# Branch-projection PSUM bank assignment, and the placement of the prompt cross-attention scores among the projection units

A Trainium2 kernel in raw Bass, reviewed for correctness before it was run.

## The reference

~~~python
import math
import jax, jax.numpy as jnp
from jax import lax
import numpy as np
D_MODEL = 1024
BATCH = 1
SEQ = 256
DEPTH = 2
DEC_BATCH = 8
DEC_SEQ = 8
PAST_LEN = 2048
PAGE_SIZE = 128
GLA_HEADS = 4
GLA_DK = D_MODEL // 16
GLA_DV = D_MODEL // 8
GLA_LOWRANK = 16
GLA_TAU = 16.0
RET_HEADS = 4
RET_DK = D_MODEL // 16
RET_DV = D_MODEL // 8
ROPE_BASE = 10000.0
MIX_CHUNK = 32
XA_HEADS = 4
XA_DH = D_MODEL // 8
MEM_LEN = 256
D_FF = ((8 * D_MODEL // 3 + 255) // 256) * 256
CONV_W = 3
NORM_EPS = 1e-6
N_BRANCH = 3
SPLIT_SIZES = (GLA_HEADS * GLA_DK, GLA_HEADS * GLA_DK, GLA_HEADS * GLA_DV, GLA_HEADS * GLA_DV, GLA_LOWRANK,
               RET_HEADS * RET_DK, RET_HEADS * RET_DK, RET_HEADS * RET_DV, RET_HEADS * RET_DV,
               XA_HEADS * XA_DH, N_BRANCH * D_MODEL)
IN_COLS = sum(SPLIT_SIZES)
kernel_name = 'gla_retnet_memxattn_convffn_step'
def rms_norm(x, g, eps=NORM_EPS):
    xf = x.astype(jnp.float32)
    y = xf * lax.rsqrt(jnp.mean(xf * xf, axis=-1, keepdims=True) + eps)
    return (y * g.astype(jnp.float32)).astype(x.dtype)
def head_group_norm(x, g, eps=1e-5):
    xf = x.astype(jnp.float32)
    mu = jnp.mean(xf, axis=-1, keepdims=True)
    xc = xf - mu
    var = jnp.mean(xc * xc, axis=-1, keepdims=True)
    return (xc * lax.rsqrt(var + eps) * g.astype(jnp.float32)).astype(x.dtype)
def rope(x, pos):
    half = x.shape[-1] // 2
    inv = ROPE_BASE ** (-jnp.arange(half, dtype=jnp.float32) / half)
    ang = pos.astype(jnp.float32)[:, None] * inv[None, :]
    cos = jnp.cos(ang)[None, :, None, :]
    sin = jnp.sin(ang)[None, :, None, :]
    xf = x.astype(jnp.float32)
    x1, x2 = xf[..., :half], xf[..., half:]
    return jnp.concatenate([x1 * cos - x2 * sin, x1 * sin + x2 * cos], axis=-1).astype(x.dtype)
def chunked_gated_linear_attention(q, k, v, log_a, s0, chunk):
    B, L, H, K = q.shape
    V = v.shape[-1]
    n = L // chunk
    def blocks(t):
        return jnp.moveaxis(t.astype(jnp.float32).reshape(B, n, chunk, H, t.shape[-1]), 1, 0)
    causal = jnp.tril(jnp.ones((chunk, chunk), dtype=bool))
    def step(S, inp):
        qc, kc, vc, lc = inp
        b = jnp.cumsum(lc, axis=1)
        b_last = b[:, -1]
        q_dec = qc * jnp.exp(b)
        k_dec = kc * jnp.exp(-b)
        k_end = kc * jnp.exp(b_last[:, None] - b)
        scores = jnp.where(causal, jnp.einsum('bthk,bshk->bhts', q_dec, k_dec), 0.0)
        o = jnp.einsum('bthk,bhkv->bthv', q_dec, S) + jnp.einsum('bhts,bshv->bthv', scores, vc)
        S = jnp.exp(b_last)[..., None] * S + jnp.einsum('bshk,bshv->bhkv', k_end, vc)
        return S, o
    S, o = lax.scan(step, s0.astype(jnp.float32), (blocks(q), blocks(k), blocks(v), blocks(log_a)))
    o = jnp.moveaxis(o, 0, 1).reshape(B, L, H, V)
    return o.astype(v.dtype), S.astype(s0.dtype)
def memory_kv(mem, g, w_mem_kv):
    B, M, _ = mem.shape
    kv = rms_norm(mem, g) @ w_mem_kv
    k, v = jnp.split(kv, 2, axis=-1)
    return k.reshape(B, M, XA_HEADS, XA_DH), v.reshape(B, M, XA_HEADS, XA_DH)
def memory_attention(q, mem_k, mem_v):
    s = jnp.einsum('blhd,bmhd->bhlm', q, mem_k).astype(jnp.float32) * (XA_DH ** -0.5)
    p = jax.nn.softmax(s, axis=-1).astype(mem_v.dtype)
    return jnp.einsum('bhlm,bmhd->blhd', p, mem_v)
def layer(x, pos, s_gla, s_ret, conv_buf, mem_k, mem_v, p):
    B, L, D = x.shape
    chunk = math.gcd(L, MIX_CHUNK)
    h = rms_norm(x, p['norm1_g'])
    proj = h @ p['w_in']
    split_at = np.cumsum(SPLIT_SIZES)[:-1].tolist()
    gq, gk, gv, gr, ga, rq, rk, rv, rg, xq, gates = jnp.split(proj, split_at, axis=-1)
    log_a = jax.nn.log_sigmoid((ga @ p['gla_a_up'] + p['gla_a_b']).astype(jnp.float32)) / GLA_TAU
    o_gla, s_gla_new = chunked_gated_linear_attention(
        gq.reshape(B, L, GLA_HEADS, GLA_DK) * (GLA_DK ** -0.5),
        gk.reshape(B, L, GLA_HEADS, GLA_DK),
        gv.reshape(B, L, GLA_HEADS, GLA_DV),
        log_a.reshape(B, L, GLA_HEADS, GLA_DK), s_gla, chunk)
    o_gla = rms_norm(o_gla, p['gla_onorm_g'].reshape(GLA_HEADS, GLA_DV)).reshape(B, L, -1) * jax.nn.silu(gr)
    ret_log_decay = jnp.log(1.0 - 2.0 ** (-5.0 - jnp.arange(RET_HEADS, dtype=jnp.float32)))
    log_g = jnp.broadcast_to(ret_log_decay[None, None, :, None], (B, L, RET_HEADS, RET_DK))
    o_ret, s_ret_new = chunked_gated_linear_attention(
        rope(rq.reshape(B, L, RET_HEADS, RET_DK), pos),
        rope(rk.reshape(B, L, RET_HEADS, RET_DK), pos) * (RET_DK ** -0.5),
        rv.reshape(B, L, RET_HEADS, RET_DV), log_g, s_ret, chunk)
    o_ret = head_group_norm(o_ret, p['ret_gnorm_g'].reshape(RET_HEADS, RET_DV)).reshape(B, L, -1) * jax.nn.silu(rg)
    o_xa = memory_attention(xq.reshape(B, L, XA_HEADS, XA_DH), mem_k, mem_v).reshape(B, L, -1)
    gate = jax.nn.sigmoid((gates + p['b_gate']).astype(jnp.float32)).astype(x.dtype).reshape(B, L, N_BRANCH, D)
    merged = (gate[:, :, 0] * (o_gla @ p['w_br_gla'])
              + gate[:, :, 1] * (o_ret @ p['w_br_ret'])
              + gate[:, :, 2] * (o_xa @ p['w_br_xa']))
    x = x + merged @ p['w_out']
    h2 = rms_norm(x, p['norm2_g'])
    a, b = jnp.split(h2 @ p['w_up'], 2, axis=-1)
    a_seq = jnp.concatenate([conv_buf.astype(a.dtype), a], axis=1)
    conv_w = p['conv_w']
    c = p['conv_b'] + sum(a_seq[:, j:j + L] * conv_w[j] for j in range(CONV_W))
    x = x + (jax.nn.gelu(c) * b) @ p['w_down']
    new_buf = a_seq[:, a_seq.shape[1] - (CONV_W - 1):]
    return x, s_gla_new, s_ret_new, new_buf
def setup_inputs(seed: int = 0) -> dict:
    key = jax.random.key(seed)
    ks = jax.random.split(key, 32)
    f32 = jnp.float32
    def nrm(k, shape, scale):
        return jax.random.normal(k, shape, f32) * scale
    def gain(k, shape):
        return 1.0 + 0.02 * jax.random.normal(k, shape, f32)
    return {
        'x_prompt': nrm(ks[0], (BATCH, SEQ, D_MODEL), 1.0),
        'x_sample': nrm(ks[1], (DEC_BATCH, DEC_SEQ, D_MODEL), 1.0),
        'mem_prompt': nrm(ks[2], (BATCH, MEM_LEN, D_MODEL), 1.0),
        'state_gla': nrm(ks[3], (DEPTH, DEC_BATCH, GLA_HEADS, GLA_DK, GLA_DV), 1.0),
        'state_ret': nrm(ks[4], (DEPTH, DEC_BATCH, RET_HEADS, RET_DK, RET_DV), 1.0),
        'state_ffn_conv': nrm(ks[5], (DEPTH, DEC_BATCH, CONV_W - 1, D_FF), 1.0),
        'cache_mem_k': nrm(ks[6], (DEPTH, DEC_BATCH, MEM_LEN, XA_HEADS, XA_DH), 1.0),
        'cache_mem_v': nrm(ks[7], (DEPTH, DEC_BATCH, MEM_LEN, XA_HEADS, XA_DH), 1.0),
        'norm1_g': gain(ks[8], (DEPTH, D_MODEL)),
        'w_in': nrm(ks[9], (DEPTH, D_MODEL, IN_COLS), D_MODEL ** -0.5),
        'gla_a_up': nrm(ks[10], (DEPTH, GLA_LOWRANK, GLA_HEADS * GLA_DK), GLA_LOWRANK ** -0.5),
        'gla_a_b': nrm(ks[11], (DEPTH, GLA_HEADS * GLA_DK), 0.1),
        'gla_onorm_g': gain(ks[12], (DEPTH, GLA_HEADS * GLA_DV)),
        'ret_gnorm_g': gain(ks[13], (DEPTH, RET_HEADS * RET_DV)),
        'mem_norm_g': gain(ks[14], (DEPTH, D_MODEL)),
        'w_mem_kv': nrm(ks[15], (DEPTH, D_MODEL, 2 * XA_HEADS * XA_DH), D_MODEL ** -0.5),
        'w_br_gla': nrm(ks[16], (DEPTH, GLA_HEADS * GLA_DV, D_MODEL), (GLA_HEADS * GLA_DV) ** -0.5),
        'w_br_ret': nrm(ks[17], (DEPTH, RET_HEADS * RET_DV, D_MODEL), (RET_HEADS * RET_DV) ** -0.5),
        'w_br_xa': nrm(ks[18], (DEPTH, XA_HEADS * XA_DH, D_MODEL), (XA_HEADS * XA_DH) ** -0.5),
        'b_gate': nrm(ks[19], (DEPTH, N_BRANCH * D_MODEL), 0.02),
        'w_out': nrm(ks[20], (DEPTH, D_MODEL, D_MODEL), D_MODEL ** -0.5),
        'norm2_g': gain(ks[21], (DEPTH, D_MODEL)),
        'w_up': nrm(ks[22], (DEPTH, D_MODEL, 2 * D_FF), D_MODEL ** -0.5),
        'conv_w': nrm(ks[23], (DEPTH, CONV_W, D_FF), CONV_W ** -0.5),
        'conv_b': nrm(ks[24], (DEPTH, D_FF), 0.02),
        'w_down': nrm(ks[25], (DEPTH, D_FF, D_MODEL), D_FF ** -0.5),
        'final_g': gain(ks[26], (D_MODEL,)),
    }
def reference(x_prompt, x_sample, mem_prompt, state_gla, state_ret, state_ffn_conv, cache_mem_k, cache_mem_v,
              norm1_g, w_in, gla_a_up, gla_a_b, gla_onorm_g, ret_gnorm_g, mem_norm_g, w_mem_kv,
              w_br_gla, w_br_ret, w_br_xa, b_gate, w_out, norm2_g, w_up, conv_w, conv_b, w_down, final_g):
    Bp, Lp, _ = x_prompt.shape
    Ls = x_sample.shape[1]
    pos_p = jnp.arange(Lp, dtype=jnp.int32)
    pos_s = PAST_LEN + jnp.arange(Ls, dtype=jnp.int32)
    dt = x_prompt.dtype
    xp, xs = x_prompt, x_sample
    p_gla, p_ret, p_conv, p_mk, p_mv = [], [], [], [], []
    s_gla, s_ret, s_conv = [], [], []
    for i in range(DEPTH):
        p = {'norm1_g': norm1_g[i], 'w_in': w_in[i], 'gla_a_up': gla_a_up[i], 'gla_a_b': gla_a_b[i],
             'gla_onorm_g': gla_onorm_g[i], 'ret_gnorm_g': ret_gnorm_g[i], 'w_br_gla': w_br_gla[i],
             'w_br_ret': w_br_ret[i], 'w_br_xa': w_br_xa[i], 'b_gate': b_gate[i], 'w_out': w_out[i],
             'norm2_g': norm2_g[i], 'w_up': w_up[i], 'conv_w': conv_w[i], 'conv_b': conv_b[i], 'w_down': w_down[i]}
        mk, mv = memory_kv(mem_prompt, mem_norm_g[i], w_mem_kv[i])
        xp, g_new, r_new, c_new = layer(
            xp, pos_p,
            jnp.zeros((Bp, GLA_HEADS, GLA_DK, GLA_DV), dt),
            jnp.zeros((Bp, RET_HEADS, RET_DK, RET_DV), dt),
            jnp.zeros((Bp, CONV_W - 1, D_FF), dt), mk, mv, p)
        p_gla.append(g_new); p_ret.append(r_new); p_conv.append(c_new); p_mk.append(mk); p_mv.append(mv)
        xs, g_new, r_new, c_new = layer(
            xs, pos_s, state_gla[i], state_ret[i], state_ffn_conv[i], cache_mem_k[i], cache_mem_v[i], p)
        s_gla.append(g_new); s_ret.append(r_new); s_conv.append(c_new)
    y_prompt = rms_norm(xp, final_g)
    y_sample = rms_norm(xs, final_g)
    p_state_gla = jnp.stack(p_gla)
    p_state_ret = jnp.stack(p_ret)
    p_state_ffn_conv = jnp.stack(p_conv)
    p_cache_mem_k = jnp.stack(p_mk)
    p_cache_mem_v = jnp.stack(p_mv)
    s_state_gla = jnp.stack(s_gla)
    s_state_ret = jnp.stack(s_ret)
    s_state_ffn_conv = jnp.stack(s_conv)
    return (y_prompt, y_sample, p_state_gla, p_state_ret, p_state_ffn_conv, p_cache_mem_k, p_cache_mem_v,
            s_state_gla, s_state_ret, s_state_ffn_conv)
_drawn_inputs = setup_inputs
def setup_inputs(seed=0):
    import zlib
    import numpy as np
    out = dict(_drawn_inputs(seed))
    spreads = {}
    factors = {'gla_onorm_g': 5.651,
     'ret_gnorm_g': 5.49,
     'mem_norm_g': 7.74,
     'b_gate': 8.0,
     'conv_b': 3.616,
     'final_g': 7.77}
    for name, (base, spread) in spreads.items():
        noise = np.random.default_rng([zlib.crc32(name.encode()), seed]).standard_normal(out[name].shape)
        drawn = base * np.exp(spread * noise) if base else spread * noise
        out[name] = __import__('jax').numpy.asarray(drawn.astype(out[name].dtype))
    for name, factor in factors.items():
        out[name] = (out[name] * factor).astype(out[name].dtype)
    return out
~~~

## The kernel before

This version passed the check below.

Parts that the change does not touch are left out, as marked.

~~~python
import math
from contextlib import ExitStack
import concourse.bass as bass
import numpy as np
from concourse import mybir
D_MODEL, SEQ, DEPTH, DEC_BATCH, DEC_SEQ, PAST = 1024, 256, 2, 8, 8, 2048
HEADS, DK, DV, LOWRANK, CHUNK, MEM = 4, 64, 128, 16, 32, 256
D_FF, CONV_W, ROPE_BASE = 2816, 3, 10000.0
P = 128
KT_ = D_MODEL // P
NS = DEC_BATCH * DEC_SEQ
T = SEQ + NS
NCH = SEQ // CHUNK
FT = D_FF // P
FA, FB = 12, 10
ARENA = 25728
UW = 8 * P
XSCALE = float(DV) ** -0.5
U_PAR, U_MK, U_MV, U_GA, U_XQ, U_QK, U_GV, U_RV, U_SIL, U_GATE = 0, 1, 5, 9, 10, 14, 22, 26, 30, 38
U_BR, U_OUT, U_UP1, U_DN1, U_UP2, U_DN2, UNITS = 62, 74, 82, 106, 118, 138, 148
C_N1, C_N2, C_MN, C_BG, C_CW, C_CB, C_AB, C_ON, C_GN, C_AU = 0, 8, 16, 24, 48, 114, 136, 138, 142, 146
C_CS = C_AU + 256
NPAR = C_CS + FT * 16
K_ID, K_ONE, K_CEN, K_PERM, K_MASK, K_COS, K_SIN = 0, 128, 256, 384, 512, 832, 1152
K_DQ, K_DK, K_RST, K_DE, K_BM, K_CM, NCON = 1472, 2112, 2752, 3072, 3076, 3084, 3088
def build_trunk(nc, w, x_in, mem_in, cache_k, cache_v, st_in, consts, final_g,
                y_out, pst_out, sst_out, conv_out, mk_out, mv_out):
    f32, f32r, u32 = mybir.dt.float32, mybir.dt.float32r, mybir.dt.uint32
    ALU, ACT, AX = mybir.AluOpType, mybir.ActivationFunctionType, mybir.AxisListType
    EPS, GEPS = 1e-6, 1e-5
    ctx = ExitStack()
    with ctx:
        def sb(name, shape, dt=f32):
            return ctx.enter_context(nc.sbuf_tensor(name, shape, dt))
        def sem(name):
            return ctx.enter_context(nc.semaphore(name))
# ... lines 37 to 57 left out
        def ar(n):
            free[0] += n
            assert free[0] <= ARENA, free[0]
            return free[0] - n
        def at(o, *dims):
            n = math.prod(dims)
# ... lines 64 to 66 left out
            if len(dims) == 3:
                v = v.rearrange("p (a b c) -> p a b c", a=dims[0], b=dims[1])
            return v
        o_qk = ar(8 * T)
        qd, kd = at(o_qk, 4, T), at(o_qk + 4 * T, 4, T)
        o_v = ar(6 * 512)
        vt = at(o_v, 2, 3, 512)
        memraw = at(o_v, KT_, MEM)
        o_sil = ar(8 * T)
        sil = at(o_sil, 8, T)
# ... lines 77 to 82 left out
        G = at(o_g, 24, T)
        o_s = ar(4736 + 1024)
        S = at(o_s, NCH, P)
# ... lines 86 to 88 left out
        scm = at(o_s + 4096, 2 * T)
        memK, memV, xq = at(o_g, 4, MEM), at(o_g + 1024, 2, 512), at(o_g + 2048, 4, T)
        cache = at(o_g + 3328, 4, 1024)
        pp = at(o_g + 7424, 2, 2, MEM)
        pT = at(o_g + 8448, 2, 2, MEM)
        sS = at(o_g + 9472, 512)
        zsb, tmpa, ln1 = at(o_sil, 2, T), at(o_sil + 2 * T, 2, T), at(o_sil + 4 * T, 2, T)
        bcum, eb = at(o_sil + 6 * T, 2, T), at(o_gn, 2, T)
        enb, ee = at(o_sil + 2 * T, 2, T), at(o_sil + 4 * T, 2, T)
        rt = at(o_gn + 2 * T, 2, T)
        osb, gsq, gri, of_ = at(o_gn, 2 * T), at(o_gn + 2 * T, 2 * T), at(o_ke, 2 * T), at(o_ke + 2 * T, 2 * T)
        PART = (slice(0, 2 * SEQ), slice(2 * SEQ, 2 * T))
        TOK = (slice(0, SEQ), slice(SEQ, T))
        def heads(v):
            return v.rearrange("p (e t) -> p e t", e=2)
        sq, sqa, hf = at(o_gn, 2, T), at(o_gn + 2 * T, T), at(o_qk, 8, T)
        acc, mt = at(o_ke, 2, T), at(o_kt, 2, T)
        mf = at(o_qk, 8, T)
        AP_ = 258 + 80
        apad = [at(o_g + i * 340, 340) for i in range(2)]
        cc = [[at(o_g + 700 + (3 * i + k) * 340, 340) for k in range(3)] for i in range(2)]
        gg = [at(o_g + 2800 + i * 340, 340) for i in range(2)]
        ff, tb = at(o_g + 3500, 2, T), at(o_g + 3500 + 2 * T, 2, T)
        ident, ones, cent, perm = (con[:, k:k + P] for k in (K_ID, K_ONE, K_CEN, K_PERM))
        pb = [ctx.enter_context(nc.psum_tensor(f"bank{i}", [P, 512], f32)) for i in range(8)]
        A, C, B = pb[0:2], pb[2:4], pb[4:8]
        RB = [A[0], A[1], B[3]]
        loaded = [sem(f"unit_loaded{i}") for i in range(4)]
        hi_ready, lo_ready, unit_done = sem("hi_ready"), sem("lo_ready"), sem("unit_done")
        x_in_s, con_s, mem_s, fg_s = sem("x_loaded"), sem("consts_loaded"), sem("mem_loaded"), sem("final_g_loaded")
        cache_s = [sem(f"cache_loaded{i}") for i in range(4)]
        st_s = [sem(f"state_loaded{i}") for i in range(2)]
        out_s = {n: sem(f"stored_{n}") for n in ("mk", "mv", "pst", "sst0", "sst1", "conv", "y")}
        sq_ready, sq_used = sem("square_ready"), sem("square_added")
        ss_done = sem("square_sum_over_features_done")
        rs_ready, hf_ready, hh_ready, hl_ready = sem("rms_ready"), sem("normed_ready"), sem("normed_hi_ready"), sem("normed_lo_ready")
        mh_ready, ml_ready = sem("mem_hi_ready"), sem("mem_lo_ready")
        memk_ready, rmt_done, rmt_ready = sem("memk_ready"), sem("mem_rms_turned"), sem("mem_rms_by_row")
        evac = sem("scalar_evacuated")
        memv_ready = sem("memv_ready")
        xscore, xmax, xexp, xp_ready = sem("xscores_done"), sem("xmax_ready"), sem("xexp_ready"), sem("xprobs_ready")
        xpt, xpt_ready, xo_done, xoh, xol = sem("xprobs_turned"), sem("xprobsT_ready"), sem("xout_done"), sem("xout_hi"), sem("xout_lo")
        xk_used, xv_used, xst = sem("cache_k_used"), sem("cache_v_used"), sem("sample_scoresT_ready")
        z_done, ln_ready, b_ready, eb_ready = sem("z_done"), sem("ln_ready"), sem("cumsum_ready"), sem("decays_ready")
        rot_done, rot_used, ke_ready, qd_ready = sem("rot_done"), sem("rot_used"), sem("kend_ready"), sem("qdkd_ready")
        v_ready, kt_done, kt_ready, ktm_ready, ktc_ready = (sem(n) for n in ("v_ready", "kendT_done", "kendT_ready", "kendT_of_batches", "kendT_of_chunks"))
# ... lines 135 to 149 left out
        ACT_PER, DVE_PER = PER["act"], PER["dve"]
# ... lines 151 to 192 left out
        def _(act):
# ... lines 194 to 215 left out
            for j in range(KT_):
                act.wait_ge(mem0_s[j // 4], 16)
                if j >= 2:
                    act.wait_ge(sq_used, j - 1)
                nc.scalar.activation(sq[:, j % 2, 0:MEM], memraw[:, j, :], ACT.Square).then_inc(sq_ready, 1)
            act.wait_ge(ss_done, 1)
            nc.scalar.activation(rs[:, 0:MEM], B[0][:, 0:MEM], ACT.Sqrt, bias=zp[:, 0:1], scale=1.0 / D_MODEL).then_inc(rs_ready, 1)
            act.wait_ge(x_in_s, 32)
            for j in range(4):
                act.wait_ge(sq_used, 8 + j - 1)
                nc.scalar.activation(sq[:, j % 2, :], x[:, j, :], ACT.Square).then_inc(sq_ready, 1)
            with act.Fori(0, DEPTH) as lv:
# ... lines 228 to 234 left out
                for j in range(KT_):
                    nc.scalar.activation(hh[:, j, 0:MEM], memraw[:, j, :], ACT.Copy, scale=par[:, C_MN + j:C_MN + j + 1]).then_inc(mh_ready, 1)
                act.wait_ge(last_done, lv + 1)
                hi(2)
# ... lines 239 to 254 left out
                act.wait_ge(memk_ready, lv * 4 + 4)
                act.dma_start(mk_out[lv], memK).then_inc(out_s["mk"], 16)
                act.wait_ge(rmt_ready, 1)
                for u in range(U_MV, U_GA):
                    done(u)
                    if u == U_GA - 1:
                        for mtile in range(2):
                            nc.scalar.activation(memV[:, mtile, :], B[mtile][:, :], ACT.Copy, scale=rmem_t[:, 8 * mtile:8 * mtile + 1]).then_inc(memv_ready, 1)
                    hi(u + 4)
                    for j in (2 * (u - U_MV), 2 * (u - U_MV) + 1):
                        act.wait_ge(hf_ready, lv * 8 + j + 1)
                        nc.scalar.activation(oh[:, j, :], hf[:, j, :], ACT.Copy).then_inc(hh_ready, 1)
                act.wait_ge(memv_ready, lv * 2 + 2)
                act.dma_start(mv_out[lv], memV).then_inc(out_s["mv"], 16)
                done(U_GA)
                nc.scalar.activation(tmpa[0:LOWRANK, 0, :], A[U_GA % 2][0:LOWRANK, 0:T], ACT.Copy).then_inc(evac, 1)
                hi(U_GA + 4)
                for h in range(4):
                    u = U_XQ + h
                    done(u)
                    nc.scalar.activation(xq[:, h, :], A[u % 2][:, 0:T], ACT.Copy).then_inc(evac, 1)
                    hi(u + 4)
                def xexp_(e):
# ... lines 278 to 281 left out
                    for a in range(2):
                        i = nc.scalar.activation(pp[:, e % 2, a, :], bank[:, a * MEM:(a + 1) * MEM], ACT.Exp,
                                                 bias=sml[:, 4 * e + 2 + a:4 * e + 3 + a], scale=XSCALE,
                                                 accum_out=sml[:, 20 + 2 * e + a:21 + 2 * e + a])
# ... lines 286 to 295 left out
                        i = nc.scalar.activation(oh[:, 8 + e, 0:SEQ], B[e][:, 0:SEQ], ACT.Copy)
                    else:
                        i = nc.scalar.activation(oh[:, 8:12, SEQ:T], C[1][:, 0:256].rearrange("p (h t) -> p h t", h=4), ACT.Copy)
                    i.then_inc(xoh, 1)
                def load_k(b):
                    act.wait_ge(xk_used, lv * 8 + b - 3)
                    act.dma_start(cache[:, b % 4, :], cache_k[lv, b]).then_inc(cache_s[b % 4], 16)
                def load_v(b):
                    if b < 4:
                        act.wait_ge(xk_used, lv * 8 + b + 5)
                    else:
                        act.wait_ge(xv_used, lv * 7 + b - 3)
                    act.dma_start(cache[:, b % 4, :], cache_v[lv, b]).then_inc(cache_s[b % 4], 16)
                def qk(i, dst):
                    u = U_QK + i
                    done(u)
                    nc.scalar.activation(dst, A[u % 2][:, 0:T], ACT.Copy).then_inc(evac, 1)
                    hi(u + 4)
                xexp_(0)
                xexp_(1)
                qk(0, kd[:, 0, :])
                qk(1, kd[:, 1, :])
                for p in range(2):
                    act.wait_ge(z_done, lv * 2 + p + 1)
                    link(nc.scalar.activation(zsb[:, p, :], C[p][:, 0:T], ACT.Identity, bias=par[:, C_AB + p:C_AB + p + 1]))
                wait_chain()
                for p in range(2):
                    link(nc.scalar.activation(ln1[:, p, :], zsb[:, p, :], ACT.Abs))
                wait_chain()
                for p in range(2):
                    link(nc.scalar.activation(bcum[:, p, :], ln1[:, p, :], ACT.Exp, scale=-1.0))
                wait_chain()
                for p in range(2):
                    nc.scalar.activation(ln1[:, p, :], bcum[:, p, :], ACT.Ln, bias=1.0).then_inc(ln_ready, 1)
                qk(2, qd[:, 0, :])
                qk(3, qd[:, 1, :])
                xturn(0)
                xturn(1)
                for p in range(2):
# ... lines 335 to 339 left out
                xexp_(3)
                qk(4, kd[:, 2, :])
                load_k(4)
                load_k(5)
                qk(5, kd[:, 3, :])
                xhi(0)
                xhi(1)
# ... lines 347 to 349 left out
                load_k(7)
                qk(6, qd[:, 2, :])
                load_v(0)
                load_v(1)
                qk(7, qd[:, 3, :])
                xhi(2)
                xhi(3)
# ... lines 357 to 390 left out
                def gated(u):
# ... lines 392 to 395 left out
                    else:
                        j = u - U_GATE
                        nc.scalar.activation(G[:, j, :], A[u % 2][:, 0:T], ACT.Sigmoid,
                                             bias=par[:, C_BG + j:C_BG + j + 1]).then_inc(evac, 1)
                    hi(u + 4)
                for p in range(4):
# ... lines 402 to 503 left out
        def _(dve):
            l = [0]
            V = nc.vector
# ... lines 507 to 528 left out
            dve.wait_ge(rs_ready, 1)
            V.reciprocal(rmem[:, :], rs[:, 0:MEM]).then_inc(prol, 1)
            dve.wait_ge(prol, 3)
            dve.wait_ge(rmt_done, 1)
# ... lines 533 to 539 left out
            def inverse_rms(rv):
                dve.wait_ge(rs_ready, rv)
                link(V.reciprocal(rs[:, :], rs[:, :]))
            def norm(gain, hv, xh, xl):
                for j in range(KT_ + 1):
                    if j < KT_:
# ... lines 546 to 551 left out
            with dve.Fori(0, DEPTH) as lv:
                l[0] = lv
                dve.wait_ge(hi_ready, lv * UNITS + 1)
                for j in range(KT_):
                    dve.wait_ge(mh_ready, lv * 8 + j + 1)
                    V.scalar_tensor_tensor(out=hl[:, j, 0:MEM], in0=memraw[:, j, :], scalar=par[:, C_MN + j:C_MN + j + 1],
                                           in1=hh[:, j, 0:MEM].bitcast(f32), op0=ALU.mult, op1=ALU.subtract).then_inc(ml_ready, 1)
                for j in range(4, KT_):
                    add_square(j, lv * 16 + 8)
                for h in range(4):
                    if h == 3:
                        inverse_rms(lv * 2 + 2)
                    dve.wait_ge(unit_done, lv * UNITS + U_MK + h + 1)
                    V.tensor_tensor(out=memK[:, h, :], in0=A[(U_MK + h) % 2][:, 0:MEM], in1=rmem[:, :], op=ALU.mult).then_inc(memk_ready, 1)
                norm(par[:, C_N1:C_N1 + 8], lv * 16, oh, ol)
                def xmaxes(e):
                    dve.wait_ge(xscore, lv * 5 + e + 1)
                    bank = B[e] if e < 4 else C[1]
                    link(V.tensor_reduce(out=sml[:, 4 * e:4 * e + 2], in_=bank[:, :].rearrange("p (a m) -> p a m", a=2),
# ... lines 571 to 606 left out
                for p in range(2):
                    dve.wait_ge(eb_ready, lv * 2 + p + 1)
                    dve.wait_ge(evac, lv * EVACS + 9)
                    V.tensor_tensor(out=ke[:, p, :], in0=kd[:, p, :], in1=ee[:, p, :], op=ALU.mult).then_inc(ke_ready, 1)
                    dve.wait_ge(ke_ready, lv * 4 + p + 1)
                    link(V.tensor_tensor(out=kd[:, p, :], in0=kd[:, p, :], in1=enb[:, p, :], op=ALU.mult))
# ... lines 613 to 673 left out
                for p in range(4):
# ... lines 675 to 721 left out
                        silu(5)
                    if p:
                        dve.wait_ge(olr, lv * 8 + 2 * p)
                    for j in range(2):
                        dve.wait_ge(gsr_ready, lv * 8 + 2 * p + j + 1)
                        link(V.reciprocal(gri[:, PART[j]], gri[:, PART[j]]))
                        if p == 0 and j == 0:
                            silu(6)
                        link(V.tensor_tensor(out=of_[:, PART[j]], in0=C[j][:, 0:2 * (SEQ, NS)[j]], in1=gri[:, PART[j]], op=ALU.mult))
                        V.tensor_tensor(out=heads(of_[:, PART[j]]), in0=heads(of_[:, PART[j]]), in1=sil[:, 2 * p:2 * p + 2, TOK[j]],
                                        op=ALU.mult).then_inc(of_ready, 1)
                    if p == 0:
                        silu(7)
                    for j in range(2):
                        dve.wait_ge(ohr, lv * 8 + 2 * p + j + 1)
                        V.tensor_tensor(out=hl[:, 2 * p:2 * p + 2, TOK[j]], in0=heads(of_[:, PART[j]]), in1=hh[:, 2 * p:2 * p + 2, TOK[j]].bitcast(f32),
                                        op=ALU.subtract).then_inc(olr, 1)
                dve.wait_ge(evac, lv * EVACS + 37)
                BR = [A, C, B]
                for mp in range(4):
                    for b in range(3):
                        dve.wait_ge(unit_done, lv * UNITS + U_BR + 3 * mp + b + 1)
                        for mm in range(2):
                            m = 2 * mp + mm
                            V.tensor_tensor(out=(acc if b == 0 else mt)[:, mm, :], in0=BR[b][mm][:, 0:T], in1=G[:, 8 * b + m, :],
                                            op=ALU.mult).then_inc(br_used, 1)
                        dve.wait_ge(br_used, lv * 24 + 6 * mp + 2 * b + 2)
                        if b == 1:
                            for mm in range(2):
                                link(V.tensor_tensor(out=acc[:, mm, :], in0=acc[:, mm, :], in1=mt[:, mm, :], op=ALU.add))
                        if b == 2:
                            for mm in range(2):
                                m = 2 * mp + mm
                                V.tensor_tensor(out=mf[:, m, :], in0=acc[:, mm, :], in1=mt[:, mm, :], op=ALU.add).then_inc(mg_ready, 1)
                            for mm in range(2):
                                m = 2 * mp + mm
                                dve.wait_ge(mgh, lv * 8 + m + 1)
                                V.tensor_tensor(out=ol[:, m, :], in0=mf[:, m, :], in1=oh[:, m, :].bitcast(f32),
                                                op=ALU.subtract).then_inc(mgl, 1)
                for m in range(KT_):
                    dve.wait_ge(unit_done, lv * UNITS + U_OUT + m + 1)
                    V.tensor_tensor(out=x[:, m, :], in0=x[:, m, :], in1=A[m % 2][:, 0:T], op=ALU.add).then_inc(x_ready, 1)
                    dve.wait_ge(x_ready, lv * 24 + 24 + m + 1)
# ... lines 765 to 815 left out
                AC = [A[0], A[1], C[0], C[1]]
# ... lines 817 to 828 left out
        def _(pe):
            l = [0]
            MM = nc.tensor.matmul
            def ready(u, iv=0):
                pe.wait_ge(hi_ready, l[0] * UNITS + iv + u + 1)
                pe.wait_ge(lo_ready, l[0] * UNITS + iv + u + 1)
            def three(out, s, c, n, xh, xl, first, last, flip=False):
                wh, wl = whi[:, s % 4, c:c + n], wlo[:, s % 2, c:c + n]
                prods = ((wh, xh), (wh, xl), (wl, xh))
# ... lines 838 to 842 left out
            def wait_bank(u):
# ... lines 844 to 847 left out
                elif U_XQ < u < U_GV:
                    pe.wait_ge(evac, l[0] * EVACS + u - U_GA - 1)
                elif U_SIL <= u < U_SIL + 2:
                    pe.wait_ge(v_ready, l[0] * 6 + 4 + u - U_SIL)
                elif U_SIL + 2 <= u < U_GATE + 2:
                    pe.wait_ge(sil_ready, l[0] * 8 + u - U_SIL - 1)
                elif U_GATE + 2 <= u < U_BR:
                    pe.wait_ge(evac, l[0] * EVACS + 13 + u - U_GATE - 1)
                elif U_OUT <= u < U_OUT + 2:
                    pe.wait_ge(br_used, l[0] * 24 + 24)
                elif U_OUT + 2 <= u < U_UP1:
                    pe.wait_ge(x_ready, l[0] * 24 + 24 + u - U_OUT - 1)
            def unit(u, xh, xl, n, first_wait=None, small=None):
                wait_bank(u)
                ready(u)
                for k in range(KT_):
                    if first_wait is not None:
                        pe.wait_ge(first_wait[0], first_wait[1] + k + 1)
                    wh, wl, o = whi[:, u % 4, k * P:(k + 1) * P], wlo[:, u % 2, k * P:(k + 1) * P], A[u % 2][:, 0:n]
                    for i, (a, b) in enumerate(((wh, xh), (wh, xl), (wl, xh))):
                        r = MM(o, a, b[:, k, 0:n], start=k == 0 and i == 0, stop=k == KT_ - 1 and i == 2, skip_group_check=True)
                        if small is not None and k * 3 + i < 23:
                            small(k * 3 + i)
                r.then_inc(unit_done, 1)
            def vunit(u, i, xh, xl, toks, banks, small=None):
                ready(u)
                for kk in range(2):
                    k = 2 * i + kk
                    wh, wl = whi[:, u % 4, kk * 512:(kk + 1) * 512], wlo[:, u % 2, kk * 512:(kk + 1) * 512]
                    for a, t0 in enumerate(toks):
                        for j, (x_, w_) in enumerate(((xh, wh), (xl, wh), (xh, wl))):
                            r = MM(banks[a][:, :], x_[:, k, t0:t0 + P], w_, start=k == 0 and j == 0, stop=k == KT_ - 1 and j == 2,
                                   skip_group_check=True)
                            n = kk * 3 * len(toks) + 3 * a + j
                            if small is not None and n < 17:
                                small(n)
                r.then_inc(unit_done, 1)
            def sumsq(n, bank, width=T):
                pe.wait_ge(sq_used, n)
                MM(bank[:, 0:width], ones, sqa[:, 0:width], start=True, stop=True).then_inc(ss_done, 1)
            pe.sem_inc(last_done, 1)
            pe.wait_ge(mat_s, 16)
            sumsq(8, B[0], MEM)
            pe.wait_ge(prol, 3)
            for a in range(2):
                r = MM(B[1][:, 8 * a:8 * a + 8], rmem[:, a * P:(a + 1) * P], ident[:, 0:8], start=True, stop=True, skip_group_check=True)
            r.then_inc(rmt_done, 1)
            with pe.Fori(0, DEPTH) as lv:
# ... lines 896 to 899 left out
                for k in range(KT_):
                    pe.wait_ge(mh_ready, lv * 8 + k + 1)
                    MM(A[U_MK % 2][:, 0:MEM], whi[:, U_MK, k * P:(k + 1) * P], hh[:, k, 0:MEM], start=k == 0, stop=False, skip_group_check=True)
                pe.wait_ge(lo_ready, lv * UNITS + U_MK + 1)
                for k in range(KT_):
                    MM(A[U_MK % 2][:, 0:MEM], wlo[:, U_MK, k * P:(k + 1) * P], hh[:, k, 0:MEM], start=False, stop=False, skip_group_check=True)
                for k in range(KT_):
                    pe.wait_ge(ml_ready, lv * 8 + k + 1)
                    r = MM(A[U_MK % 2][:, 0:MEM], whi[:, U_MK, k * P:(k + 1) * P], hl[:, k, 0:MEM], start=False, stop=k == KT_ - 1,
                           skip_group_check=True)
                r.then_inc(unit_done, 1)
                for h in range(4):
                    if h:
                        unit(U_MK + h, hh, hl, MEM)
                    if h == 0:
                        sumsq(lv * 16 + 16, C[1])
                for i in range(4):
                    vunit(U_MV + i, i, hh, hl, (0, P), B)
                unit(U_GA, oh, ol, T, (hl_ready, lv * 16))
                for h in range(4):
                    unit(U_XQ + h, oh, ol, T)
                pe.wait_ge(memv_ready, lv * 2 + 2)
                pe.wait_ge(evac, lv * EVACS + 5)
                for e in range(4):
                    for a in range(2):
                        r = MM(B[e][:, a * MEM:(a + 1) * MEM], xq[:, e, a * P:(a + 1) * P], memK[:, e, :], start=True, stop=True,
                               skip_group_check=True)
                    r.then_inc(xscore, 1)
                def turn(e):
                    pe.wait_ge(xp_ready, lv * 5 + e + 1)
                    bank = B[e] if e < 4 else C[1]
                    for m in range(2):
                        for a in range(2):
                            r = nc.tensor.transpose(bank[:, m * MEM + a * P:m * MEM + (a + 1) * P], pp[:, e % 2, a, m * P:(m + 1) * P], ident)
                    r.then_inc(xpt, 1)
                def pv(e):
                    pe.wait_ge(xpt_ready, lv * 5 + e + 1)
                    for m in range(2):
                        r = MM(B[e][:, 0:SEQ], memV[:, m, e * P:(e + 1) * P], pT[:, e % 2, m, :], start=m == 0, stop=m == 1, skip_group_check=True)
                    r.then_inc(xo_done, 1)
                def sample_scores(b0, i):
                    if i >= 16:
                        return
                    b, h, m = b0 + i // 8, i // 2 % 4, i % 2
                    if i % 8 == 0:
                        pe.wait_ge(cache_s[b % 4], lv * 64 + 16 * (1 + b // 4))
                    o = m * 256 + b * 32 + h * 8
                    r = MM(C[1][:, o:o + 8], cache[:, b % 4, h * MEM + m * P:h * MEM + (m + 1) * P], xq[:, h, SEQ + 8 * b:SEQ + 8 * b + 8],
                           start=True, stop=True, skip_group_check=True)
                    if i % 8 == 7:
                        r.then_inc(xk_used, 1)
                def sample_values(b0, i):
                    if i >= 16:
                        return
                    b, h, m = b0 + i // 8, i // 2 % 4, i % 2
                    if i % 8 == 0:
                        pe.wait_ge(cache_s[b % 4], lv * 64 + 16 * (3 + b // 4))
                    o = h * 64 + b * 8
                    r = MM(C[1][:, o:o + 8], cache[:, b % 4, m * 512 + h * P:m * 512 + (h + 1) * P],
                           pT[:, 0, m, b * 32 + h * 8:b * 32 + h * 8 + 8], start=m == 0, stop=m == 1, skip_group_check=True)
                    if i % 8 == 7:
                        r.then_inc(xo_done if b == 7 else xv_used, 1)
                def rot(r):
                    buf = (kd if r < 2 else qd)[:, 2 + r % 2, :]
                    pe.wait_ge(evac, lv * EVACS + 5 + 4 + r + 1)
                    if r:
                        pe.wait_ge(rot_used, lv * 4 + r)
                    else:
                        pe.wait_ge(b_ready, lv * 2 + 1)
                    MM(C[0][:, 0:T], perm, buf, start=True, stop=True).then_inc(rot_done, 1)
                unit(U_QK, oh, ol, T)
                unit(U_QK + 1, oh, ol, T)
                for p in range(2):
                    MM(C[p][:, 0:T], par[0:LOWRANK, C_AU + p * P:C_AU + (p + 1) * P], tmpa[0:LOWRANK, 0, :], start=True, stop=True).then_inc(z_done, 1)
                unit(U_QK + 2, oh, ol, T)
                unit(U_QK + 3, oh, ol, T)
                turn(0)
                turn(1)
                pe.wait_ge(ln_ready, lv * 2 + 2)
                unit(U_QK + 4, oh, ol, T, small=lambda i: sample_scores(0, i))
                unit(U_QK + 5, oh, ol, T, small=lambda i: sample_scores(2, i))
                pv(0)
                pv(1)
                turn(2)
                turn(3)
                unit(U_QK + 6, oh, ol, T, small=lambda i: sample_scores(4, i))
                rot(0)
                unit(U_QK + 7, oh, ol, T, small=lambda i: sample_scores(6, i))
                pv(2)
                pv(3)
# ... lines 990 to 994 left out
                for a in range(2):
                    for m in range(2):
                        r = nc.tensor.transpose(C[1][:, a * MEM + m * P:a * MEM + (m + 1) * P], sS[:, m * 256 + a * P:m * 256 + (a + 1) * P], ident)
                r.then_inc(xscore, 1)
                vunit(U_GV + 1, 1, oh, ol, toks, B)
                vunit(U_GV + 2, 2, oh, ol, toks, B)
# ... lines 1001 to 1004 left out
                pe.wait_ge(xpt_ready, lv * 5 + 5)
                pe.wait_ge(evac, lv * EVACS + 13)
                pe.wait_ge(xol, lv * 5 + 4)
                def turn_keys(p):
# ... lines 1009 to 1022 left out
                def chunk_update(p, i):
                    if i >= NCH:
                        return
                    j, e = i // 2, i % 2
                    h = 2 * (p % 2) + e
                    r = MM(B[j // 2][:, (j % 2 * 2 + e) * P:(j % 2 * 2 + e + 1) * P], kTc[:, e, j * P:(j + 1) * P],
                           vt[:, p // 2, j // 2, h * P:(h + 1) * P], start=True, stop=True, skip_group_check=True)
                    if i == NCH - 1:
# ... lines 1031 to 1040 left out
                def output(p, i):
                    if i < 6:
                        e, a = i % 2, i // 2
                        h = 2 * (p % 2) + e
                        if a < 2:
                            o, t0 = C[0][:, e * SEQ + a * P:e * SEQ + (a + 1) * P], e * SEQ + a * P
                            MM(o, vt[:, p // 2, a, h * P:(h + 1) * P], scm[:, t0:t0 + P], start=i == 0, stop=False, skip_group_check=True)
                        else:
                            t0 = 2 * SEQ + e * NS
                            MM(C[1][:, e * NS:(e + 1) * NS], vt[:, p // 2, 2, h * P:(h + 1) * P], scm[:, t0:t0 + NS], start=e == 0, stop=False,
                               skip_group_check=True)
                    elif i < 6 + NCH - 1:
                        c = i - 5
                        MM(heads(C[0][:, :])[:, :, c * CHUNK:(c + 1) * CHUNK], S[:, c - 1, :], qz[:, :, c * CHUNK:(c + 1) * CHUNK],
                           start=False, stop=c == NCH - 1, skip_group_check=True)
                    elif i < 6 + NCH - 1 + DEC_BATCH:
                        b = i - 6 - NCH + 1
                        r = MM(heads(C[1][:, 0:2 * NS])[:, :, 8 * b:8 * b + 8], s0[:, p % 2, b, :], qz[:, :, SEQ + 8 * b:SEQ + 8 * b + 8],
                               start=False, stop=b == 7, skip_group_check=True)
                        if b == 7:
                            r.then_inc(o_done, 1)
                pe.wait_ge(qz_zero, 2)
                for p in range(4):
# ... lines 1064 to 1071 left out
                    for a in range(2):
                        MM(heads(C[0][:, :])[:, :, a * P:(a + 1) * P], kd[:, p, a * P:(a + 1) * P], qz[:, :, a * P:(a + 1) * P],
                           start=True, stop=True, skip_group_check=True)
                    MM(heads(C[1][:, 0:2 * NS]), kd[:, p, T - P:T], qz[:, :, SEQ:T], start=True, stop=True,
                       skip_group_check=True).then_inc(sc_done, 1)
                    gated(u + 1)
                    pe.wait_ge(ktm_ready, lv * 8 + 2 * p + 2)
                    pe.wait_ge(kt_ready, lv * 4 + 4)
                    pe.wait_ge(v_ready, lv * 6 + 6)
                    gated(u + 2, lambda i: sample_update(p, i))
                    pe.wait_ge(s_ready, lv * 8 + 2 * p + 2)
                    pe.wait_ge(st_s[p % 2], lv * 32 + 16 * (1 + p // 2))
                    pe.wait_ge(scm_ready, lv * 16 + 4 * p + 4)
                    gated(u + 3, lambda i: output(p, i))
                    gated(u + 4)
                    if p >= 2:
                        pe.wait_ge(osb_ready, lv * 4 + 2 * (p - 2) + 2)
                        MM(C[0][:, :], cent, osb[:, PART[0]], start=True, stop=True)
                        MM(C[1][:, 0:2 * NS], cent, osb[:, PART[1]], start=True, stop=True).then_inc(xc_done, 1)
                    gated(u + 5)
                    pe.wait_ge(snew, lv * 8 + 2 * p + 2)
                    pe.wait_ge(gsq_ready, lv * 8 + 2 * p + 2)
                    MM(B[2][:, :], ones, gsq[:, PART[0]], start=True, stop=True)
                    MM(B[3][:, 0:2 * NS], ones, gsq[:, PART[1]], start=True, stop=True).then_inc(gss_done, 1)
                    gated(u + 6)
                    gated(u + 7)
                BR = [A, C, B]
                pe.wait_ge(evac, lv * EVACS + 37)
                for mp in range(4):
                    for b in range(3):
                        u = U_BR + 3 * mp + b
                        if mp == 0 and b < 2:
                            pe.wait_ge(olr, lv * 8 + 4 * b + 4)
                        if mp:
                            pe.wait_ge(br_used, lv * 24 + 6 * (mp - 1) + 2 * b + 2)
                        ready(u)
                        for mm in range(2):
                            for k in range(4):
                                xh, xl = (oh[:, 8 + k, :], ol[:, 8 + k, :]) if b == 2 else (hh[:, 4 * b + k, :], hl[:, 4 * b + k, :])
                                r = three(BR[b][mm][:, 0:T], u, (mm * 4 + k) * P, P, xh, xl, k == 0, k == 3)
                        r.then_inc(unit_done, 1)
                for m in range(KT_):
                    unit(U_OUT + m, oh, ol, T, (mgl, lv * 8) if m == 0 else None)
                def up_unit(u, i, bank, first=False):
                    ready(u, i * 4)
                    for k in range(KT_):
                        if first:
                            pe.wait_ge(hl_ready, lv * 16 + 8 + k + 1)
                            if k == KT_ - 1:
                                sumsq(lv * 16 + 24, B[3])
                        r = three(bank[:, 0:T], u, k * P, P, hh[:, k, :], hl[:, k, :], k == 0, k == KT_ - 1)
                    r.then_inc(unit_done, 1)
                def up_pair(u0, j0, s, i, banks, first=False):
                    pe.wait_ge(f_ready, lv * FT + i * 2 + (j0 + s - 1 + 8))
                    up_unit(u0 + 2 * s, i, banks[2 * s], first)
                    up_unit(u0 + 2 * s + 1, i, banks[2 * s + 1])
                def ups(u0, n, j0, banks, peel):
                    if peel:
# ... lines 1130 to 1136 left out
                def downs(u0, n, j0, banks):
                    u = u0
                    for q in range(2):
                        for i in range(n // 2):
# ... lines 1141 to 1144 left out
                            for kk in range(2):
                                for mm in range(4):
                                    k = 2 * i + kk
                                    r = three(banks[q][mm][:, 0:T], u, (kk * 4 + mm) * P, P, oh[:, k, :], ol[:, k, :], k == 0, k == n - 1)
                            r.then_inc(unit_done, 1)
                            u += 1
                AC = [A[0], A[1], C[0], C[1]]
# ... lines 1152 to 1160 left out
EVACS = 37
PER = {"act": 6, "dve": 234}
# ... lines 1163 to 1228 left out
def kernel(**inputs):
# ... lines 1230 to 1247 left out
    args = [nc.dram_tensor(k, v.shape, mybir.dt.float32, kind="ExternalInput").ap() for k, v in data.items()]
    args += [nc.dram_tensor(k, s, mybir.dt.float32, kind="ExternalOutput").ap() for k, s in outs.items()]
# ... lines 1250 to 1262 left out
~~~

## The change

The change removes two PE stalls per layer. The first branch-projection unit goes to B[2:4] instead of the A pair, so PE need not wait for the last gate units to be evacuated from A before it starts the branch products. The prompt cross-attention scores move behind the first QK unit, so PE has work while the last xq copy drains. ACT evacuates that QK unit before the softmax exponentials, to match the new PE order.

~~~diff
--- before.py
+++ after.py
@@ -112,8 +112,10 @@
         ident, ones, cent, perm = (con[:, k:k + P] for k in (K_ID, K_ONE, K_CEN, K_PERM))
         pb = [ctx.enter_context(nc.psum_tensor(f"bank{i}", [P, 512], f32)) for i in range(8)]
         A, C, B = pb[0:2], pb[2:4], pb[4:8]
         RB = [A[0], A[1], B[3]]
+        def branch_banks(mp, b):
+            return B[2:4] if (mp, b) == (0, 0) else (A, C, B)[b]
         loaded = [sem(f"unit_loaded{i}") for i in range(4)]
         hi_ready, lo_ready, unit_done = sem("hi_ready"), sem("lo_ready"), sem("unit_done")
         x_in_s, con_s, mem_s, fg_s = sem("x_loaded"), sem("consts_loaded"), sem("mem_loaded"), sem("final_g_loaded")
         cache_s = [sem(f"cache_loaded{i}") for i in range(4)]
@@ -310,11 +312,11 @@
                     u = U_QK + i
                     done(u)
                     nc.scalar.activation(dst, A[u % 2][:, 0:T], ACT.Copy).then_inc(evac, 1)
                     hi(u + 4)
+                qk(0, kd[:, 0, :])
                 xexp_(0)
                 xexp_(1)
-                qk(0, kd[:, 0, :])
                 qk(1, kd[:, 1, :])
                 for p in range(2):
                     act.wait_ge(z_done, lv * 2 + p + 1)
                     link(nc.scalar.activation(zsb[:, p, :], C[p][:, 0:T], ACT.Identity, bias=par[:, C_AB + p:C_AB + p + 1]))
@@ -736,15 +738,14 @@
                         dve.wait_ge(ohr, lv * 8 + 2 * p + j + 1)
                         V.tensor_tensor(out=hl[:, 2 * p:2 * p + 2, TOK[j]], in0=heads(of_[:, PART[j]]), in1=hh[:, 2 * p:2 * p + 2, TOK[j]].bitcast(f32),
                                         op=ALU.subtract).then_inc(olr, 1)
                 dve.wait_ge(evac, lv * EVACS + 37)
-                BR = [A, C, B]
                 for mp in range(4):
                     for b in range(3):
                         dve.wait_ge(unit_done, lv * UNITS + U_BR + 3 * mp + b + 1)
                         for mm in range(2):
                             m = 2 * mp + mm
-                            V.tensor_tensor(out=(acc if b == 0 else mt)[:, mm, :], in0=BR[b][mm][:, 0:T], in1=G[:, 8 * b + m, :],
+                            V.tensor_tensor(out=(acc if b == 0 else mt)[:, mm, :], in0=branch_banks(mp, b)[mm][:, 0:T], in1=G[:, 8 * b + m, :],
                                             op=ALU.mult).then_inc(br_used, 1)
                         dve.wait_ge(br_used, lv * 24 + 6 * mp + 2 * b + 2)
                         if b == 1:
                             for mm in range(2):
@@ -917,15 +918,8 @@
                     vunit(U_MV + i, i, hh, hl, (0, P), B)
                 unit(U_GA, oh, ol, T, (hl_ready, lv * 16))
                 for h in range(4):
                     unit(U_XQ + h, oh, ol, T)
-                pe.wait_ge(memv_ready, lv * 2 + 2)
-                pe.wait_ge(evac, lv * EVACS + 5)
-                for e in range(4):
-                    for a in range(2):
-                        r = MM(B[e][:, a * MEM:(a + 1) * MEM], xq[:, e, a * P:(a + 1) * P], memK[:, e, :], start=True, stop=True,
-                               skip_group_check=True)
-                    r.then_inc(xscore, 1)
                 def turn(e):
                     pe.wait_ge(xp_ready, lv * 5 + e + 1)
                     bank = B[e] if e < 4 else C[1]
                     for m in range(2):
@@ -967,8 +961,15 @@
                     else:
                         pe.wait_ge(b_ready, lv * 2 + 1)
                     MM(C[0][:, 0:T], perm, buf, start=True, stop=True).then_inc(rot_done, 1)
                 unit(U_QK, oh, ol, T)
+                pe.wait_ge(memv_ready, lv * 2 + 2)
+                pe.wait_ge(evac, lv * EVACS + 5)
+                for e in range(4):
+                    for a in range(2):
+                        r = MM(B[e][:, a * MEM:(a + 1) * MEM], xq[:, e, a * P:(a + 1) * P], memK[:, e, :], start=True, stop=True,
+                               skip_group_check=True)
+                    r.then_inc(xscore, 1)
                 unit(U_QK + 1, oh, ol, T)
                 for p in range(2):
                     MM(C[p][:, 0:T], par[0:LOWRANK, C_AU + p * P:C_AU + (p + 1) * P], tmpa[0:LOWRANK, 0, :], start=True, stop=True).then_inc(z_done, 1)
                 unit(U_QK + 2, oh, ol, T)
@@ -1094,10 +1095,8 @@
                     MM(B[2][:, :], ones, gsq[:, PART[0]], start=True, stop=True)
                     MM(B[3][:, 0:2 * NS], ones, gsq[:, PART[1]], start=True, stop=True).then_inc(gss_done, 1)
                     gated(u + 6)
                     gated(u + 7)
-                BR = [A, C, B]
-                pe.wait_ge(evac, lv * EVACS + 37)
                 for mp in range(4):
                     for b in range(3):
                         u = U_BR + 3 * mp + b
                         if mp == 0 and b < 2:
@@ -1107,9 +1106,9 @@
                         ready(u)
                         for mm in range(2):
                             for k in range(4):
                                 xh, xl = (oh[:, 8 + k, :], ol[:, 8 + k, :]) if b == 2 else (hh[:, 4 * b + k, :], hl[:, 4 * b + k, :])
-                                r = three(BR[b][mm][:, 0:T], u, (mm * 4 + k) * P, P, xh, xl, k == 0, k == 3)
+                                r = three(branch_banks(mp, b)[mm][:, 0:T], u, (mm * 4 + k) * P, P, xh, xl, k == 0, k == 3)
                         r.then_inc(unit_done, 1)
                 for m in range(KT_):
                     unit(U_OUT + m, oh, ol, T, (mgl, lv * 8) if m == 0 else None)
                 def up_unit(u, i, bank, first=False):
~~~

## The check

The check is the build for the chip, then a run in the instruction-level simulator with its race detector on. The run must end, and the outputs must be finite and agree with the reference within bounds. The ways it can end:

A. it passes
B. a data race: two accesses to the same memory (SBUF, PSUM or DRAM) that nothing orders, a PSUM bank conflict among them
C. a semaphore race: a wait that different increments can meet, or an increment or clear that is not ordered with a wait and can change what the wait sees
D. deadlock or hang: instructions wait on each other for ever, whether the build finds the cycle, the simulator stops, or the run times out
E. NaN or inf turns up in an output or on the way
F. wrong values: finite, but they differ from the reference by more than the check allows
G. a read of memory that was never written or still holds another tile's data, or an access out of bounds
H. the build refuses the kernel: no space, an operand or instruction that the hardware rules do not allow, or a check of the builder such as low-precision accumulation
I. the chip stops the program with an error

## The review, before the run

**Riskiest: who still owns B[2] and B[3] when unit 62 starts.**

In the branch loop, `(mp, b) == (0, 0)` now writes `B[2:4]`. Their last earlier use is the p=3 pass of the norm sums: `MM(B[2][:, :], ones, gsq[:, PART[0]]...)` and `MM(B[3][:, 0:2 * NS], ...).then_inc(gss_done, 1)`. By the dataflow, ACT takes the root of those banks into `gri` and raises `gsr_ready`; for p=3 that reaches lv*8+8. PE may overwrite the banks only after that.

The waits left in front of unit 62:
- `olr >= lv*8 + 4*b + 4` is +4 for b=0. This covers pairs p=0 and p=1 only. The p=3 read is implied only by +7/+8, which PE awaits at b=1.
- `ready(62)` needs `hi(62)`. ACT issues it at the end of `gated(58)`, because `hi(u + 4)` closes each unit. No `lo` call appears in the visible DVE code, so `lo_ready` appears to come from another engine and to depend on unit 60 being done.
- The preceding `gated(61)` waits for `evac >= 13 + 61 - 38 - 1 = 35`. That is gate 21, unit 59 (`u + 5` of p=3).

PE issues the norm sums after `gated(u + 5)`. If ACT evacuates unit 59 and then takes the roots, evac 35 says nothing about them. The ACT body is not shown, but DVE's order hints at it: `silu(5)`, then the `gsr_ready` wait and reciprocal, then `silu(6)`. That fits ACT doing unit u+5, the roots, then unit u+6.

The removed `pe.wait_ge(evac, lv * EVACS + 37)` would have ordered the roots, since it follows all gate evacuations. Nothing visible replaces it: there is no wait on `gsr_ready` lv*8+8 or `olr` lv*8+8 for b=0. Units 60 and 61 give time, but time is not an order. The Trainium skill's PSUM page says PE and ACT in the same bank and quadrant collide and must be guarded by semaphore. This is the least trusted place. It would be safe only if the hidden ACT code takes the p=3 roots before evacuating unit 59.

**Other branch banks.**
- (1,0) returns to A. It waits `br_used >= lv*24 + 2`, and DVE raises that only after its own `evac >= +37`. A is therefore free. Safe.
- (0,1) writes C after `olr >= +8`, which follows DVE's reads of C. Safe.
- (0,2) writes B[0] and B[1]. PE passed `snew >= lv*8 + 8` before the p=3 norm sums. Safe.
- DVE reads through the same `branch_banks(mp, b)` helper, so producer and consumer agree. G is complete through DVE's evac wait.
- `br_used` still makes 24 increments per layer, and U_OUT's wait on +24 holds.
- Each bank opens with k==0 as the start product, so stale contents do not matter.

**Moved scores.**
- Unit 14 waits for evac +4 (GA and xq 0–2), and A[0] is then free. It needs nothing from the scores.
- The scores still wait for `memv_ready` and evac +5. They use B[0..3], and unit 14 writes only A[0].
- ACT now runs `qk(0)` first. It needs unit 14, which precedes the scores on PE. `xexp_(0)` then needs DVE's max, which needs the scores. There is no cycle.
- With the old ACT order, the exponentials would still come after unit 14, so that order could not deadlock either.
- Evac numbering is unchanged: GA 1, xq 2–5, qk(0) 6. EVACS stays 37.
- `kd[:, 0, :]` overlays `hf`, but `done(U_QK)` follows unit GA, which waited for all eight `hl_ready`. Safe.
- z_done into C[0] and C[1] still follows unit 15.

**Numerics, shapes, reads.** The products, dtypes and tile extents are the same. B[2] and B[3] are full 512-column banks and T is 320. No unwritten read is introduced. If the root did read overwritten sums the values would be wrong, but an unordered access should be reported first.

A 0.26, B 0.65, C 0.02, D 0.03, E 0.005, F 0.02, G 0.01, H 0.003, I 0.002.

Forecast: B

## The result

The version failed with a data race.

~~~text
PsumBankConflict: PSUM bank conflict (core 0): PE WRITE(bank6) and the earlier Activation READ(bank6) both use PSUM bank 6, partitions 0-31, and nothing orders them: the earlier instruction is Activation instruction #242 and engine PE is only synchronized with Activation instructions through #240. Two engines may not access one 2048-byte PSUM bank within the same 32-partition quadrant at the same time, reads included and whether or not their bytes overlap (here partitions 0-127 on Activation and 0-127 on PE): the bank is one single-ported RAM per partition and the hardware does not arbitrate. On trn2 the NEFF runs to completion and NRT reports TRAINIUM_NC_ERROR_TYPE_PSUM_COLLISION (NRT_EXEC_COMPLETED_WITH_ERR, code 1004), a colliding read can return corrupted data and a colliding Activation or DVE write is mostly dropped; measured for every pairing of a PE write, an Activation read or write and a DVE read or write in one block, clean across quadrants and across banks. Order the two with a semaphore wait, or put them on different banks. (neuron-cc's scheduler fences such pairs, in a pass concourse does not run; Tile serializes the accesses to each PSUM bank.)
Prior Instruction I-1086 : ACT Activation wait:S[o_square_summed]>=R[Activation_tmp_348] out=[dt.float32@arena_set+8192:[[25728, 128], [1, 512]]] in=[dt.float32@bank6_set:[[512, 128], [1, 512]], dt.float32@zp_set+1:[[2, 128], [1, 1]], 0.0078125, 0] func=ActivationFunctionType.Sqrt  update:S[o_rms_ready]++1
Current Instruction I-5751 :  PE Matmult wait:S[lo_ready]>=R[PE_tmp_5747] out=[dt.float32@bank6_set:[[512, 128], [1, 320]]] in=[dt.float32r@hh_set:[[2560, 128], [1, 320]], dt.float32r@whi_set+2048:[[4096, 128], [1, 128]]] start_tensor_calc=True stop_tensor_calc=False tile_size=(128, 128) tile_position=(0, 0) 
~~~

## The repair

A later version passed the same check. Against the failing version:

~~~diff
--- before.py
+++ after.py
@@ -1093,18 +1093,20 @@
                     pe.wait_ge(snew, lv * 8 + 2 * p + 2)
                     pe.wait_ge(gsq_ready, lv * 8 + 2 * p + 2)
                     MM(B[2][:, :], ones, gsq[:, PART[0]], start=True, stop=True)
                     MM(B[3][:, 0:2 * NS], ones, gsq[:, PART[1]], start=True, stop=True).then_inc(gss_done, 1)
                     gated(u + 6)
                     gated(u + 7)
                 for mp in range(4):
                     for b in range(3):
                         u = U_BR + 3 * mp + b
+                        if mp == 0 and b == 0:
+                            pe.wait_ge(gsr_ready, lv * 8 + 8)
                         if mp == 0 and b < 2:
                             pe.wait_ge(olr, lv * 8 + 4 * b + 4)
                         if mp:
                             pe.wait_ge(br_used, lv * 24 + 6 * (mp - 1) + 2 * b + 2)
                         ready(u)
                         for mm in range(2):
                             for k in range(4):
                                 xh, xl = (oh[:, 8 + k, :], ol[:, 8 + k, :]) if b == 2 else (hh[:, 4 * b + k, :], hl[:, 4 * b + k, :])
                                 r = three(branch_banks(mp, b)[mm][:, 0:T], u, (mm * 4 + k) * P, P, xh, xl, k == 0, k == 3)
~~~

## Why

The fault is a missing order between ACT's read of B[2] for the norm root and PE's first branch product, which the change moves onto B[2].

**Identifying the two instructions.** `B = pb[4:8]`, so B[2] is `pb[6]`, the tool's bank6.
- The current instruction reads `whi_set+2048`. Each weight slot is 1024 columns, so this is slot 2. Unit `U_BR` = 62 uses slot 62 % 4 = 2.
- It reads `hh_set` at its start, writes 320 columns and has `start_tensor_calc=True`. That is mp=0, b=0, mm=0, k=0: the first product of unit 62, which `branch_banks` sends to `B[2:4]`.
- The prior instruction is an ACT `Sqrt` over all 512 columns of bank6, with scale 0.0078125 = 1/128. It waits on `o_square_summed` and raises `o_rms_ready`. This fits the root of the norm sums that PE writes with `MM(B[2][:, :], ones, gsq[:, PART[0]], ...)`.

The pair index is p=3 by elimination. PE writes these banks in every pair, so an unordered root from an earlier pair would have met one of those writes before unit 62.

**Why nothing ordered them.** After the change, PE passes these waits between the p=3 sums and unit 62:
- `gated(u + 6)` and `gated(u + 7)` are units 60 and 61. Their bank waits reach evac 13 + 61 - 38 - 1 = 35, the evacuation of unit 59.
- `pe.wait_ge(olr, lv * 8 + 4 * b + 4)` with b=0 asks for +4. DVE raises `olr` twice per pair, so +4 covers p=0 and p=1.
- `ready(60)`, `ready(61)` and `ready(62)` ask only for the weights.

None of these implies the p=3 root. The tool says the same in its own numbers: the read is Activation #242, and PE is synchronized only through #240.

Two edits combined to make this. The new bank choice put unit 62 on banks whose last reader is that root. The removal of `pe.wait_ge(evac, lv * EVACS + 37)` took away a wait on the last gate evacuation. That wait guarded A, which unit 62 no longer uses. If ACT takes the p=3 roots before its last gate evacuation, the same wait would also have covered B[2] and B[3].

**The repair.** The one added condition is `pe.wait_ge(gsr_ready, lv * 8 + 8)`, for mp=0 and b=0 only. DVE waits on `gsr_ready` at `lv * 8 + 2 * p + j + 1`, so there are eight values per layer. Value +8 belongs to p=3, j=1, the later root. With the raises made by one in-order engine, +8 means that both roots are complete, in B[2] and in B[3]. This cures the fault: the writer now waits for the reader.

It adds no cycle. The roots need `gss_done`, which PE raises before units 60, 61 and 62. The version with this wait passed.

**What the repair keeps.** The repair leaves alone the moved cross-attention scores, the earlier `qk(0)`, the `branch_banks` helper and DVE's use of it. The passing version keeps all of them.

**What is not settled.** The ACT code around the roots and the definition of `gsr_ready` are not visible. That `gsr_ready` is the tool's `o_rms_ready` follows from its use and from the repair. Which instruction #240 is stays open; the evacuation of unit 59 or something just after it would fit. Restoring the evac +37 wait instead is not run, and it would bring back the stall. A conflict on bank7 was not reported, since the tool names one pair, but the same missing order applied to B[3].

## On a chip

Yes, it can do harm. The Trainium skill's PSUM page (PSUM — Partial Sum Buffer) measures a PE write against a ScalarE read in one bank and quadrant as `PSUM_COLLISION`: the run ends with status 1004 and the read mostly returns wrong data. If PE got ahead of the root altogether, the two instructions show that the root would be taken of branch products in the 320 columns that PE overwrites; whether the two meet in a given run depends on how long units 60 and 61 last and on when ACT takes the root, which nothing shown measures.

## The review in hindsight

The review was right. The deciding step was to ask who last reads B[2] and B[3] and then put a number on each wait PE still passes. It found `olr` +4 covering p=0 and p=1 only, and evac 35 stopping at unit 59. Its remark that "Units 60 and 61 give time, but time is not an order" kept two units of matmuls from passing as protection.

It also named the waits that would close the gap, `gsr_ready` lv*8+8 or `olr` lv*8+8, and the repair uses the first.

One step is stronger than its ground. "The removed `pe.wait_ge(evac, lv * EVACS + 37)` would have ordered the roots, since it follows all gate evacuations" holds only if ACT takes the p=3 roots before its last gate evacuation. DVE's order suggests that but does not prove it. The earlier version is no proof either, because its branch units used A, C and B[0:2], not B[2:4]. The forecast did not depend on this.

## What to carry to other kernels

When a result moves to another PSUM bank, find the last access to the new bank by each other engine and point to the wait that proves it complete. The waits that guarded the old bank need not cover it. When a wait is removed because its named purpose is gone, list what else it ordered through the other engine's program order. Compute each remaining threshold to the exact pair or unit it covers: here `olr` +4 reached pair 1, while the read that mattered belonged to pair 3.
